# A change to a kernel

A Trainium2 kernel in raw Bass. Each change is traced through the code before it is run; then its result is given, and at the end why.

## The inputs

From the reference program:

~~~python
D_MODEL = 1024
BATCH = 1
SEQ = 512
DEPTH = 1
GRID_W = 64
CTX_LEN = 256
EPS = 1e-6
N_MOD = 6
F32 = jnp.float32
GLA_HEADS = 4
GLA_DK = 128
GLA_DV = 256
GLA_QK = GLA_HEADS * GLA_DK
GLA_V = GLA_HEADS * GLA_DV
GLA_RANK = 16
GLA_TAU = 16.0
GLA_CHUNK = 64
FNET_GROUPS = 4
FNET_WIDTH = D_MODEL
FNET_GROUP_DIM = FNET_WIDTH // FNET_GROUPS
SSD_INNER = 2 * D_MODEL
SSD_HEADDIM = 64
SSD_HEADS = SSD_INNER // SSD_HEADDIM
SSD_GROUPS = 4
SSD_STATE = 128
SSD_CONV = 5
SSD_CONV_DIM = SSD_INNER + 2 * SSD_GROUPS * SSD_STATE
SSD_CHUNK = 64
N_EXPERTS = 16
N_EXPERT_GROUPS = 4
EXPERTS_PER_GROUP = N_EXPERTS // N_EXPERT_GROUPS
TOP_K = 2
D_FF_EXPERT = 512
PROJ_SIZES = (
    GLA_QK,
    GLA_QK,
    GLA_V,
    GLA_V,
    GLA_RANK,
    GLA_RANK,
    FNET_WIDTH,
    SSD_INNER,
    SSD_CONV_DIM,
    SSD_HEADS,
    SSD_HEADS,
    D_MODEL,
    D_MODEL,
    D_MODEL,
)
D_IN_PROJ = sum(PROJ_SIZES)
kernel_name = 'hybrid_gla_fnet_ssd_moe_diffusion_trunk'
~~~

The reference program's inputs, by name, type and shape:

~~~text
x: float32 [1, 512, 1024]
c: float32 [1, 1024]
ctx: float32 [1, 256, 1024]
c_ctx: float32 [1024]
ada_w: float32 [1, 1024, 6144]
ada_b: float32 [1, 6144]
norm1_g: float32 [1, 1024]
norm2_g: float32 [1, 1024]
w_in: float32 [1, 1024, 12384]
gla_a_w: float32 [1, 2, 16, 512]
gla_a_b: float32 [1, 2, 512]
gla_norm_g: float32 [1, 256]
gla_proj: float32 [1, 1024, 1024]
fnet_proj: float32 [1, 1024, 1024]
ssd_conv_w: float32 [1, 5, 3072]
ssd_conv_b: float32 [1, 3072]
ssd_dt_bias: float32 [1, 2, 32]
ssd_a_log: float32 [1, 2, 32]
ssd_d: float32 [1, 32]
ssd_norm_g: float32 [1, 2048]
ssd_proj: float32 [1, 2048, 1024]
w_out: float32 [1, 1024, 1024]
router_w: float32 [1024, 16]
router_b: float32 [16]
exp_w1: float32 [1, 16, 1024, 512]
exp_w3: float32 [1, 16, 1024, 512]
exp_w2: float32 [1, 16, 512, 1024]
final_g: float32 [1024]
~~~

## The kernel

This version passes the check below. Parts that the changes do not touch are left out, as marked.

~~~python
from contextlib import ExitStack
import numpy as np
import concourse.bass as bass
from concourse import mybir
F32 = mybir.dt.float32
BF16 = mybir.dt.bfloat16
I32 = mybir.dt.int32
ALU = mybir.AluOpType
ACT = mybir.ActivationFunctionType
AX = mybir.AxisListType
P = 128
D = 1024
# ... lines 13 to 16 left out
TL = T // P
# ... lines 18 to 30 left out
NE, NG, EPG, FF = 16, 4, 4, 512
# ... lines 32 to 41 left out
ROWS_A_TILE = 32
NQ = P // ROWS_A_TILE
HF = FF // NQ
DQ = D // NQ
BATCH = 2
RING = 2 * BATCH
XTILES = 2 * T // ROWS_A_TILE + 2 * NE + 4 * BATCH
# ... lines 49 to 56 left out
ROWS, NROW = spans([("dt_bias", 2 * SH), ("a_log", 2 * SH), ("ssd_d", SH), ("router_b", NE),
                    ("first16", NE), ("first4", NG), ("filled_tiles", T // ROWS_A_TILE - 1)])
SQ, NSQ = spans([("ident", P), ("upto", P), ("from", P), ("ones", P)])
def build(nc, a, out):
    with ExitStack() as ctx:
# ... lines 62 to 65 left out
        psum = ctx.enter_context(nc.psum_tensor("psum", [P, 8 * 512], F32))
# ... lines 67 to 145 left out
        S = [alloc(GW) for _ in range(2)]
# ... lines 147 to 245 left out
        g2q = alloc(DQ)
        XT = alloc(KD, ROWS_A_TILE)
# ... lines 248 to 252 left out
        xs_next = view(top[0], (KD, ROWS_A_TILE))
        score = alloc(TL, NE)
        route_b = alloc(NE)
        earlier = alloc(EPG, EPG)
        twos = alloc(NE)
        sel = alloc(TL, NE)
        ra = alloc(2, TL, NE)
        gs3 = alloc(TL * NG, 3)
        hi2 = alloc(TL * NG, 2)
        rb = alloc(3, TL, NG)
        rank4 = alloc(TL, NE)
        oh = alloc(2, TL, NE)
        slot_of = alloc(TL, NE)
        total = alloc(NE)
        cnt = alloc(NE)
        over = alloc(NE, T // ROWS_A_TILE - 2)
        ntile = alloc(NE)
        first_tile = alloc(NE + 2)
        first_tile_i = alloc(NE + 2).bitcast(I32)
        share = alloc(2, TL)
        xidx = alloc(2 * TL).bitcast(I32)
        xrow = alloc(RING * DQ)
        sg = alloc(HF)
        hg = alloc(HF)
# ... lines 277 to 284 stand in the diff
        wmem = [[alloc(8 * 512) for _ in range(3)], ring,
                [view(phase_base, (8 * 512,)), view(phase_base + 8 * 512, (8 * 512,)), alloc(8 * 512)]]
        NW = len(wmem)
        pos2 = wmem[2][2].rearrange("p (t d) -> p t d", t=TL)
        w13 = [view(off, (2, KD, FF)) for off in (wset0, 0, phase_base)]
        yback = view(wset0, (2 * TL, D))
        v_off = gate_top + GH * T + GH * NT
        oT = view(v_off, (KD, T))
        zeros = yT[:, 12:14, :].rearrange("p a b -> p (a b)")
        slots = nc.dram_tensor("slots", [XTILES * ROWS_A_TILE, D], F32).ap()
        decay_rows = nc.dram_tensor("decay_rows", [2 * SH, T], F32).ap()
        full = [sem(f"bank{b}_full") for b in range(8)]
        free = [sem(f"bank{b}_free") for b in range(8)]
        strip_in = [sem(f"strip{s}_in") for s in range(NS)]
        made = {}
        def S_(name):
            if name not in made:
                made[name] = sem(name)
            return made[name]
        turn = [0] * 8
        owner = [None] * 8
        place = {}
        nxt = {}
        def bank(key):
            b, n, _ = place[key]
            return psum[:, b * 512:(b + n) * 512]
# ... lines 311 to 314 left out
        def open_(pe, key, n=1, lo=0, hi=8):
            b = nxt.get((lo, hi), lo)
            if b + n > hi:
                b = lo
            nxt[(lo, hi)] = b + n if b + n < hi else lo
            for o in dict.fromkeys(owner[b:b + n]):
                if o is not None:
                    pe.wait_ge(*is_free(o))
            assert key not in place, key
            place[key] = (b, n, turn[b])
            turn[b] += 1
            owner[b:b + n] = [key] * n
            return bank(key)
# ... lines 328 to 346 left out
        def w_cols(w, c0, n=512, r0=0, rows=D):
            return w[r0:r0 + rows, c0:c0 + n].rearrange("(k p) n -> p k n", p=P)
        def full_strip(pe, w, c0, n=512, r0=0, rows=D):
            k = rows // P
            slot = strip(pe, [(lambda s: s[:, 0:k * n].rearrange("p (k n) -> p k n", k=k), w_cols(w, c0, n, r0, rows))])
# ... lines 352 to 354 left out
        ORDER = ([0, 1, 2, 3, 4, 5], [1, 0, 5, 4, 3, 2])
# ... lines 356 to 385 left out
        def x_turn(pe, g, m, at):
            pe.wait_ge(S_("xc_ready"), g * 4 + m + 1)
            for half in range(2):
                key = ("xtok", g, m, half)
                ps = open_(pe, key, 1, *at[half])
                for t in range(3):
                    tt = half * 3 + t
# ... lines 393 to 404 left out
        def _(pe):
# ... lines 406 to 487 left out
            def ada_strip(s):
# ... lines 489 to 491 left out
                for half in range(2):
                    for q in range(4):
                        k = half * 4 + q
                        ins = mmul(ps[32 * q:32 * q + 32, :], cpad[:, k, :], slot[:, k, :], start=(half == 0), stop=(half == 1))
# ... lines 496 to 506 left out
            def turn_rows(t):
                pe.wait_ge(S_("x_normed"), t + 1)
                for half in range(2):
                    key = ("hx", t, half)
                    ps = open_(pe, key)
                    for i in range(4):
                        k = half * 4 + i
                        ins = nc.tensor.transpose(ps[:, i * P:(i + 1) * P], xs[:, t, k * P:(k + 1) * P], ident)
                    ins.then_inc(is_full(key)[0], 1)
            def spread_pos(t, b):
                ps = open_(pe, ("pos", t), 1, b, b + 1)
                for h in range(2):
                    r = t * P // GRID_W + h
                    ins = mmul(ps[h * GRID_W:(h + 1) * GRID_W, :], ident[0:T // GRID_W, r:r + 1].to_broadcast([T // GRID_W, GRID_W]),
# ... lines 521 to 617 left out
            for g in range(SG):
# ... lines 619 to 622 left out
                for m in range(4):
                    project_T(slot, m, hT, ("x", g, m), True, *x_at[m])
                    strip_used(("x", g, m))
                    if m == 0:
                        pe.wait_ge(S_("BT_ready"), g + 1)
                        for half in range(2):
                            key = ("Btok", g, half)
                            ps = open_(pe, key, 1, *btok_at[half])
                            for t in range(3):
                                tt = half * 3 + t
# ... lines 633 to 657 left out
                def rows_of(d, h):
                    key = ("R", g, d, h)
# ... lines 660 to 662 left out
                    mmul(ps[:, :], selb[0:3 * SH, hh:hh + 1].to_broadcast([3 * SH, P]),
# ... lines 664 to 820 left out
            for h in range(GH):
                for d in range(2):
# ... lines 823 to 831 left out
                    for half in range(2):
                        key = ("ekT", n, half)
                        ps = open_(pe, key, 1, 4, 8)
                        for t in range(3):
                            ins = nc.tensor.transpose(ps[:, t * P:(t + 1) * P], ek[:, half * 3 + t, :], ident)
# ... lines 837 to 966 left out
            for name, c0 in (("g1", 2 * KD), ("g2", 5 * KD)):
                for j in range(2):
                    key = (name, j)
                    ps = open_(pe, key)
                    for i in range(4):
                        m = c0 + j * 4 + i
                        ins = mmul(ps[:, i * P:(i + 1) * P], mod[:, m, 0:1].to_broadcast([P, P]), ident,
# ... lines 974 to 1021 left out
            for k in range(KD):
                ins = mmul(ps[:, 0:NE], mod[:, 3 * KD + k, 0:1].to_broadcast([P, P]), rw[:, k, :],
# ... lines 1024 to 1031 left out
            turn_part(1, 2)
            route(1)
            out_part(slot, 1, 3)
            strip_used(("wo", 1, TL - 1))
            route(2)
            turn_part(1, 3)
            route(3)
            warm = open_(pe, ("warm",), 1, 0, 1)
            def keep_on(n):
                for _ in range(n):
                    mmul(warm[:, 0:P], ident, ident, start=True, stop=True)
            keep_on(16)
            pe.wait_ge(S_("picked"), 1)
            picks = slot_of.rearrange("p t e -> p (t e)")
            ps = open_(pe, ("total",), 1, 5, 6)
            mmul(ps[:, 0:TL * NE], ones, picks, start=True, stop=True).then_inc(is_full(("total",))[0], 1)
            ps = open_(pe, ("rank",), 1, 6, 7)
            ins = mmul(ps[:, 0:TL * NE], mask[0], picks, start=True, stop=False)
            for t in range(1, TL):
                ins = mmul(ps[:, t * NE:TL * NE], ones, picks[:, 0:(TL - t) * NE], start=False, stop=(t == TL - 1))
            ins.then_inc(is_full(("rank",))[0], 1)
            keep_on(6)
            R = ROWS_A_TILE
# ... lines 1055 to 1067 stand in the diff
                if not (isinstance(j, int) and j == 0):
                    pe.wait_ge(S_("he_ready"), j)
                    pe.sem_inc(S_("pe_passed"), 1)
                pe.wait_ge(S_("x_ready"), j + 1)
                pe.sem_inc(S_("pe_passed"), 1)
                by_q = w13[p].rearrange("p w k (j q c) -> p w k j q c", q=NQ, c=R)
                for k in range(KD):
                    for q in range(NQ):
                        ins = mmul(psU[q * R:(q + 1) * R, 0:2 * HF].rearrange("r (w j c) -> r w j c", w=2, c=R), XT[:, k, :],
                                   by_q[:, :, k, :, q, :], start=(k == 0), stop=(k == KD - 1))
                ins.then_inc(S_("u_full"), 1)
            def down(p, j):
                w2 = wmem[p][2].rearrange("p (k n) -> p k n", k=NQ)
                pe.wait_ge(S_("y_ready"), j + 1)
                pe.sem_inc(S_("pe_passed"), 1)
                pe.wait_ge(S_("heT_ready"), j + 1)
                pe.sem_inc(S_("pe_passed"), 1)
                for k in range(NQ):
                    for q in range(NQ):
                        ins = mmul(psD[q * R:(q + 1) * R, 0:DQ], heT[:, k, :],
                                   w2[:, k, q * DQ:(q + 1) * DQ], start=(k == 0), stop=(k == NQ - 1))
                ins.then_inc(S_("down_full"), 1)
            def tile(p, j, p_before):
                up(p, j)
                down(p_before, j - 1)
            def bound(e, least):
                at = first_tile_i[0:1, e:e + 1] if isinstance(e, int) else first_tile_i[0:1, bass.ds(e, 1)]
                return pe.value_load(at, min_val=least, max_val=XTILES)
            def expert(e, lo, p, p_before, arrived):
                pe.wait_ge(S_("w_in%d" % p), arrived)
                pe.sem_inc(S_("pe_passed"), 1)
                up(p, lo)
                hi = bound(e + 1, 4)
                down(p_before, lo - 1)
# ... lines 1102 to 1112 stand in the diff
                lo = bound(trio * NW + 1, 2)
                for i in range(NW):
                    p = (i + 1) % NW
                    lo = expert(trio * NW + i + 1, lo, p, i, trio * 48 + (96 if p == 0 else 48))
            n = bound(NE, 2 * NE)
            down(0, n - 1)
        @block.sync
        def _(sp):
            sp.dma_start(col, a["cols"]).then_inc(S_("cols_in"), 16)
            for n, (pieces, _, slot) in enumerate(strips):
                before = strip_before(n, slot)
                if pieces and before >= 0:
                    sp.wait_ge(*strip_over(before))
                for dst, src in pieces:
                    sp.dma_start(dst(ring[slot]), src).then_inc(strip_in[slot], 16)
                if n == 0:
                    sp.dma_start(row, a["rows"]).then_inc(S_("rows_in"), 16)
            def weights(e, p, names):
                for name in names:
                    src = a[name][0, e] if isinstance(e, int) else a[name][0, bass.ds(e, 1), :, :].rearrange("o r n -> (o r) n")
                    k = FF // P if name == "exp_w2" else KD
                    i = ("exp_w1", "exp_w3", "exp_w2").index(name)
                    sp.dma_start(wmem[p][i].rearrange("p (k n) -> p k n", k=k), src.rearrange("(k p) n -> p k n", p=P))\
# ... lines 1136 to 1151 left out
            def renew(e, p):
                used = sp.value_load(first_tile_i[0:1, e - 2:e - 1] if isinstance(e, int) else first_tile_i[0:1, bass.ds(e - 2, 1)],
                                     min_val=1, max_val=XTILES)
# ... lines 1155 to 1167 left out
        def _(act):
            run = nc.scalar.activation
            n_ = [0]
            def step(ins):
                n_[0] += 1
                ins.then_inc(S_("act_step"), 1)
                act.wait_ge(S_("act_step"), n_[0])
# ... lines 1175 to 1184 left out
            def rows_out(t):
                for half in range(2):
                    key = ("hx", t, half)
                    act.wait_ge(*is_full(key))
                    run(hT[:, 4 * half:4 * half + 4, t * P:(t + 1) * P], bank(key).rearrange("p (k t) -> p k t", t=P), ACT.Copy)\
                        .then_inc(is_free(key)[0], 1)
            def mod_out(s):
                key = ("modrow", s)
                act.wait_ge(*is_full(key))
                run(modrow[:, s * 512:(s + 1) * 512], bank(key)[:, :], ACT.Copy).then_inc(is_free(key)[0], 1)
# ... lines 1195 to 1221 left out
            run(dtT[:, C:NT], ps[0:2 * SH, 0:T], ACT.Copy)
            run(dtT[:, 0:C], ps[0:2 * SH, T:NT], ACT.Copy)
            run(lr2[2 * SH:NSM, C:NT], ps[2 * SH:NSM, 0:T], ACT.Copy)
            run(lr2[2 * SH:NSM, 0:C], ps[2 * SH:NSM, T:NT], ACT.Copy).then_inc(is_free(key)[0], 1)
# ... lines 1226 to 1229 left out
            def raw_evac(key, rn):
# ... lines 1231 to 1235 left out
                if key[0] != "C":
                    step(run(dst[:, 2:2 + C], ps[:, T:T + C], ACT.Copy))
                run(dst[:, LAT:LAT + T], ps[:, 0:T], ACT.Copy).then_inc(is_free(key)[0], 1)
            def p1_out(name, tmp):
# ... lines 1240 to 1244 left out
                run(by_half(tmp[0]), by_half(bank((name, "a"))), ACT.Copy).then_inc(S_("p1_out"), 1)
            def c11_out(name, dst, kind=ACT.Copy):
# ... lines 1247 to 1254 left out
            for g in range(SG):
# ... lines 1256 to 1277 left out
                def xtok_evac(m):
# ... lines 1279 to 1281 left out
                    for half in range(2):
                        key = ("xtok", g, m, half)
                        act.wait_ge(*is_full(key))
                        ps = bank(key)
                        run(xtok[:, half * 3:half * 3 + 3, m * P:(m + 1) * P],
                                 ps[:, 0:3 * P].rearrange("p (t n) -> p t n", t=3), ACT.Copy).then_inc(is_free(key)[0], 1)
# ... lines 1288 to 1297 left out
                for m in range(4):
                    raw_evac(("x", g, m), g * 6 + 2 + m)
                    if m == 0:
                        for half in range(2):
                            key = ("Btok", g, half)
# ... lines 1303 to 1305 left out
                            run(Btok[:, half * 3:half * 3 + 3, :], bank(key)[:, 0:3 * P].rearrange("p (t n) -> p t n", t=3),
                                ACT.Copy).then_inc(is_free(key)[0], 1)
                        if g == 0:
                            act.wait_ge(*is_full(("acsT", 0)))
                            ps = bank(("acsT", 0)).bitcast(BF16)
                            run(rowsT[0:3 * SH, :, :], ps[0:3 * SH, :].rearrange("p (d t) -> p d t", d=2), ACT.Copy)\
# ... lines 1312 to 1326 left out
                def spread(g, d):
                    if d:
                        act.wait_ge(S_("xc_ready"), g * 4 + 4)
                    for h in range(2):
                        r0 = d * SH + g * HPG + h
                        act.dma_start(E[d][h * SHD:(h + 1) * SHD, :, :],
                                      decay_rows[r0:r0 + HPG - 1:2, :].unsqueeze(0).to_broadcast([SHD, HPG // 2, T]))\
# ... lines 1334 to 1338 left out
                for d in range(2):
                    for h in range(HPG):
                        n = (g * 2 + d) * HPG + h
                        act.wait_ge(*is_free(("R", g, d, h)))
# ... lines 1343 to 1387 left out
            for i in range(2):
                act.wait_ge(*is_full(("kc", i)))
                run(kT[:, 2 * i:2 * i + 2, 0:C], by_half(bank(("kc", i))), ACT.Copy).then_inc(is_free(("kc", i))[0], 1)
            def side_evac(key):
                act.wait_ge(*is_full(key))
                dst = vtok[:, key[2], key[1] * 512:(key[1] + 1) * 512] if key[0] == "v" else gateT[:, key[1], :]
                run(dst, bank(key)[:, :], ACT.Copy).then_inc(is_free(key)[0], 1)
# ... lines 1395 to 1404 left out
            for n in range(8):
# ... lines 1406 to 1413 left out
                for half in range(2):
                    key = ("ekT", n, half)
                    act.wait_ge(*is_full(key))
                    ps = bank(key)
                    run(ekT[:, half * 3:half * 3 + 3, :], ps[:, 0:3 * P].rearrange("p (t n) -> p t n", t=3),
                             ACT.Copy).then_inc(is_free(key)[0], 1)
# ... lines 1420 to 1478 left out
            for g in range(NG4):
                for name, dst in (("ue", ueT), ("uo", uoT)):
# ... lines 1481 to 1483 left out
                    run(dst[:, g, :], bank(key)[:, 0:n], ACT.Copy).then_inc(is_free(key)[0], 1)
            act.wait_ge(*is_full(("ue_mid",)))
            run(ue_mid[0:NG4, :], bank(("ue_mid",))[0:NG4, 0:E1], ACT.Copy).then_inc(is_free(("ue_mid",))[0], 1)
# ... lines 1487 to 1490 left out
            for r in range(2):
                act.wait_ge(*is_full(("Ao", r)))
                run(Ao[:, r, :], bank(("Ao", r))[:, :], ACT.Copy).then_inc(is_free(("Ao", r))[0], 1)
            for r in range(3):
# ... lines 1495 to 1497 left out
                run(dst.rearrange("p (i c) -> p i c", i=2),
                    bank(("Ae", r))[0:n, :].rearrange("p (i c) -> p i c", i=2)[:, :, 0:2 * C1], ACT.Copy)\
                    .then_inc(is_free(("Ae", r))[0], 1)
            for g in range(NG4):
                act.wait_ge(*is_full(("fo", g)))
                run(fyO[:, g, :], bank(("fo", g))[:, 0:E1], ACT.Copy).then_inc(is_free(("fo", g))[0], 1)
            for g in range(NG4 + 1):
                act.wait_ge(*is_full(("fe", g)))
                n, dst = (P, fyE[:, g, :]) if g < NG4 else (NG4, fyE0[0:NG4, :])
                run(dst, bank(("fe", g))[0:n, 0:E1], ACT.Copy).then_inc(is_free(("fe", g))[0], 1)
            run(small[:, 54:55], ones[:, 0:1], ACT.Sqrt)
            def x1_square(j, t):
                n = j * TL + t
                act.wait_ge(S_("x1_ready"), n + 1)
                if n:
                    act.wait_ge(S_("x_ss"), TT + n)
                run(junk2[:, 0:512], xr[:, t, j * 512:(j + 1) * 512], ACT.Square, accum_out=small[:, n:n + 1])\
                    .then_inc(S_("x_ss"), 1)
            def x1_turned(j, t):
                key = ("x1T", j, t)
                act.wait_ge(*is_full(key))
                run(x1T[:, 4 * j:4 * j + 4, t * P:(t + 1) * P], bank(key).rearrange("p (k t) -> p k t", t=P), ACT.Copy)\
                    .then_inc(is_free(key)[0], 1)
            for j in range(2):
                for t in range(TL):
                    x1_square(j, t)
                    x1_turned(j, t)
            act.dma_start(frow, a["final_row"]).then_inc(S_("frow_in"), 16)
            act.wait_ge(S_("x_var"), TT + 2)
            run(small[:, 16:16 + TL], small[:, 8:8 + TL], ACT.Sqrt).then_inc(S_("x_std"), 1)
            act.wait_ge(S_("logits"), 1)
            run(score, score, ACT.Sigmoid).then_inc(S_("scored"), 1)
            for t in range(TL):
                run(yo[:, t, :].rearrange("p (q j c) -> p j q c", q=NQ, c=ROWS_A_TILE),
# ... lines 1532 to 1551 stand in the diff
                dst = slots[bass.ds(last * (BATCH * ROWS_A_TILE), BATCH * ROWS_A_TILE), q * DQ:(q + 1) * DQ]
                act.dma_start(dst.rearrange("(i r) c -> r i c", i=BATCH),
                              ysb[q * ROWS_A_TILE:(q + 1) * ROWS_A_TILE, bass.ds((last & 1) * (BATCH * DQ), BATCH * DQ)]
# ... lines 1555 to 1560 stand in the diff
                    act.wait_ge(S_("x_ss"), TT + 2 * TL + t)
                run(junk2, xr[:, t, :], ACT.Square, accum_out=small[:, 32 + t:33 + t]).then_inc(S_("x_ss"), 1)
                act.wait_ge(S_("x_var"), TT + 2 + t + 1)
                run(small[:, 48 + t:49 + t], small[:, 40 + t:41 + t], ACT.Sqrt).then_inc(S_("x_std"), 1)
        @block.vector
        def _(dve):
            v = nc.vector
            n_ = [0]
            def step(ins):
                n_[0] += 1
                ins.then_inc(S_("dve_step"), 1)
                dve.wait_ge(S_("dve_step"), n_[0])
            ada_done = [0]
            def ada_sum(n):
                for q in range(ada_done[0], min(ada_done[0] + n, 8 * KD)):
                    s, k = 4 + q // KD, q % KD
                    slot, acc, c = ada_slot[s % 2], ada_acc[s % NA], c_("c")
                    if k == 0:
                        dve.wait_ge(S_("ada_in%d" % (s % 2)), 16 * ((s - 4) // 2 + 1))
                        if s >= 4 + NA:
                            dve.wait_ge(S_("ada_turned"), s - 3 - NA)
                        ins = v.tensor_scalar(acc, slot[:, 0, :], c[:, 0:1], None, ALU.mult)
                    else:
# ... lines 1584 to 1616 left out
            v.tensor_tensor(mod[:, 0:16, :], bank(key)[:, 0:32].rearrange("p (m j) -> p m j", j=2),
                            c_("ada_b")[:, 0:16].unsqueeze(2).to_broadcast([P, 16, 2]), ALU.add)\
# ... lines 1619 to 1626 left out
            for t in range(TC, TT):
                for half in range(2):
                    dve.wait_ge(*is_free(("hx", t, half)))
# ... lines 1630 to 1646 left out
            v.tensor_tensor(x_, ps[:, 0:TT * 64].rearrange("p (t h) -> p t h", t=TT),
                                 r_("dt_bias").unsqueeze(1).to_broadcast([P, TT, 64]), ALU.add).then_inc(is_free(("dt",))[0], 1)
# ... lines 1649 to 1657 left out
            v.scalar_tensor_tensor(tmpd[0], dt, -1.0, nega.unsqueeze(1).to_broadcast([P, TT, 64]),
# ... lines 1659 to 1783 left out
            for d in range(2):
                far, near = ORDER[d][0:2]
                hs = slice(d * SH, (d + 1) * SH)
                ins = v.tensor_tensor(wend[:, far, hs], wend[:, far, hs], eend[:, near, hs], ALU.mult)
# ... lines 1788 to 1799 left out
            for g in range(SG):
# ... lines 1801 to 1841 left out
                def exponents(d, h):
                    n = (g * 2 + d) * HPG + h
                    at = d * SH + g * HPG + h
                    key = ("R", g, d, h)
# ... lines 1846 to 2011 left out
            def decays(n, i):
# ... lines 2013 to 2032 left out
                else:
                    ref = pc[:, :, P // 2:P // 2 + 1]
                    step(v.tensor_tensor(dd, pc[:, :, 1:P + 1] if d == 0 else pc[:, :, 0:P],
                                         ref.to_broadcast([P, TT, P]), ALU.subtract))
# ... lines 2037 to 2053 left out
            for h in range(GH):
                for d in range(2):
# ... lines 2056 to 2073 left out
                    v.tensor_tensor(sc, ps[:, :].rearrange("p (c l) -> p c l", c=TL),
                                         mask[d].unsqueeze(1).to_broadcast([P, TL, P]), ALU.mult).then_inc(is_free(key)[0], 1)
# ... lines 2076 to 2115 left out
            for c in range(TL):
                o = otok[:, c, :].rearrange("p (h q) -> p h q", h=GH)
                ins = v.tensor_tensor(o, o, gss[:, c, :].unsqueeze(2).to_broadcast([P, GH, GDV]), ALU.mult)
# ... lines 2119 to 2236 left out
            for name in ("g1", "g2"):
                for j in range(2):
# ... lines 2239 to 2241 left out
                    else:
                        for q in range(2):
                            rows = slice((2 * j + q) * ROWS_A_TILE, (2 * j + q + 1) * ROWS_A_TILE)
                            ins = v.tensor_copy(g2q[rows, :], bank((name, j))[rows, q * DQ:(q + 1) * DQ])
                    ins.then_inc(is_free((name, j))[0], 1)
            for j in range(2):
                dve.wait_ge(*is_free(("g1", j)))
                dve.wait_ge(*is_free(("g2", j)))
            for m in range(KD):
                key = ("pb", m)
                dve.wait_ge(S_("gb_ready"), 3 * (m // 4 + 1))
                dve.wait_ge(*is_free(("gb%d" % (m // 4), "a")))
                dve.wait_ge(*is_full(key))
                ps = bank(key)
                v.tensor_copy(Zg[:, 0:E1], ps[:, 512:512 + E1]).then_inc(S_("odd_out"), 1)
                dve.wait_ge(S_("odd_out"), m + 1)
                step(v.tensor_tensor(Zb[:, 0:E1], ps[:, 0:E1], Zg[:, 0:E1], ALU.add))
                v.tensor_tensor(Zb[:, T - 1:H:-1], ps[:, 1:H], Zg[:, 1:H], ALU.subtract).then_inc(is_free(key)[0], 1)
                dve.wait_ge(*is_free(key))
                step(v.tensor_tensor(Zg, Zb, gateT[:, m, :], ALU.mult))
                v.tensor_tensor(mT[:, m, :], mT[:, m, :], Zg, ALU.add).then_inc(S_("mT_ready"), 1)
                dve.wait_ge(S_("mT_ready"), m + 1)
            dve.wait_ge(S_("rw_in"), 16)
            v.tensor_tensor(rwa, rw, modA[:, 2, :].unsqueeze(2).to_broadcast([P, KD, NE]), ALU.mult).then_inc(S_("rw_scaled"), 1)
            first4 = r_("first4")
# ... lines 2267 to 2273 stand in the diff
            for j in range(2):
                for t in range(TL):
                    key = ("wo", j, t)
                    dve.wait_ge(*is_full(key))
                    ps = bank(key)
                    sl = slice(j * 512, (j + 1) * 512)
                    v.tensor_tensor(yo[:, t, sl], ps[:, :], g1row[:, sl], ALU.mult).then_inc(is_free(key)[0], 1)
                    dve.wait_ge(*is_free(key))
                    v.tensor_tensor(xr[:, t, sl], xr[:, t, sl], yo[:, t, sl], ALU.add).then_inc(S_("x1_ready"), 1)
            key = ("route_b",)
            dve.wait_ge(*is_full(key))
            v.tensor_copy(route_b, bank(key)[:, 0:NE]).then_inc(is_free(key)[0], 1)
            dve.wait_ge(*is_free(key))
            dve.wait_ge(S_("x_ss"), TT + 2 * TL)
            step(v.tensor_tensor(small[:, 28:28 + TL], small[:, 0:TL], small[:, TL:2 * TL], ALU.add))
            v.tensor_scalar(small[:, 8:8 + TL], small[:, 28:28 + TL], 1.0 / D, EPS, ALU.mult, ALU.add).then_inc(S_("x_var"), 1)
            dve.wait_ge(S_("x_std"), TT + 2)
            step(v.reciprocal(small[:, 24:24 + TL], small[:, 16:16 + TL]))
            G = TL * NG
            key = ("route",)
            dve.wait_ge(*is_full(key))
            over_e = lambda x: x.unsqueeze(2).to_broadcast([P, TL, NE])
            over_t = lambda x: x.unsqueeze(1).to_broadcast([P, TL, NE])
# ... lines 2297 to 2304 left out
            mine, other = q.unsqueeze(3).to_broadcast(in_group), q.unsqueeze(2).to_broadcast(in_group)
# ... lines 2306 to 2313 left out
            v.tensor_tensor(beats[:, :, :, EPG:], other, mine, ALU.is_equal)
            step(v.tensor_reduce(red, gs, AX.X, ALU.max))
            step(v.tensor_tensor(found, gs, red.unsqueeze(2).to_broadcast(groups), ALU.is_equal))
            v.tensor_tensor(beats[:, :, :, EPG:], beats[:, :, :, EPG:], earlier.unsqueeze(1).to_broadcast(in_group), ALU.mult)
            step(v.tensor_tensor(found, found, r_("first4").unsqueeze(1).to_broadcast(groups), ALU.mult))
            step(v.tensor_reduce(red, found, AX.X, ALU.max))
            v.tensor_reduce(rank4.rearrange("p t (g e) -> p (t g) e", g=NG), beats, AX.X, ALU.add)
            step(v.tensor_tensor(best, found, red.unsqueeze(2).to_broadcast(groups), ALU.is_equal))
            v.scalar_tensor_tensor(slot_of.rearrange("p t (g e) -> p (t g) e", g=NG),
                                   rank4.rearrange("p t (g e) -> p (t g) e", g=NG), 2.0,
                                   best.rearrange("p t g -> p (t g)").unsqueeze(2).to_broadcast([P, G, EPG]),
# ... lines 2325 to 2327 left out
            step(v.tensor_reduce(red, ra[:, 0], AX.X, ALU.max))
            step(v.tensor_tensor(oh[:, 0], ra[:, 0], over_e(red), ALU.is_equal))
            step(v.tensor_tensor(oh[:, 1], slot_of, oh[:, 0], ALU.subtract))
            key = ("total",)
            dve.wait_ge(*is_full(key))
            v.tensor_reduce(total, bank(key)[:, 0:TL * NE].rearrange("p (t e) -> p e t", t=TL), AX.X, ALU.add)\
                .then_inc(is_free(key)[0], 1)
            dve.wait_ge(*is_free(key))
            more = T // ROWS_A_TILE - 2
            step(v.tensor_tensor(over, total.unsqueeze(2).to_broadcast([P, NE, more]),
                                 r_("filled_tiles")[:, 1:].unsqueeze(1).to_broadcast([P, NE, more]), ALU.is_gt))
            step(v.tensor_reduce(ntile, over, AX.X, ALU.add))
            step(v.tensor_tensor_scan(first_tile[:, 1:NE + 1], twos, ntile, 0.0, ALU.add, ALU.add))
            v.tensor_copy(first_tile_i, first_tile).then_inc(S_("tiles_known"), 1)
            step(v.tensor_scalar(cnt, first_tile[:, 0:NE], float(ROWS_A_TILE), -1.0, ALU.mult, ALU.add))
            key = ("rank",)
            dve.wait_ge(*is_full(key))
            v.tensor_tensor(sel, bank(key)[:, 0:TL * NE].rearrange("p (t e) -> p t e", t=TL), over_t(cnt), ALU.add)\
                .then_inc(is_free(key)[0], 1)
            dve.wait_ge(*is_free(key))
            both = lambda x: x.unsqueeze(1).to_broadcast([P, 2, TL, NE])
            step(v.tensor_tensor(ra, oh, both(sel), ALU.mult))
            step(v.tensor_reduce(share, ra, AX.X, ALU.add))
# ... lines 2351 to 2359 stand in the diff
            step(v.reciprocal(small[:, 60:60 + TL], red))
            step(v.tensor_tensor(share, share, small[:, 60:60 + TL].unsqueeze(1).to_broadcast([P, 2, TL]), ALU.mult))
            R = ROWS_A_TILE
            psU, psX, psD = bank(("U",)), bank(("X",)), bank(("D",))
            v.memset(ysb, 0.0).then_inc(S_("y_ready"), 1)
            over_rows = lambda x: x.unsqueeze(2).to_broadcast([P, KD, R])
            A2 = over_rows(modA[:, 2, :])
            B2 = over_rows(mod[:, 3 * KD:4 * KD, 0])
            flat = lambda x: x.rearrange("p k r -> p (k r)")
            def take_x(n, src):
                v.transpose(flat(xs_next), src).then_inc(S_("x_taken"), 1)
                dve.wait_ge(S_("x_taken"), n + 1)
                v.tensor_tensor(xs_next, xs_next, A2, ALU.mult).then_inc(S_("x_scaled"), 1)
            def give_x(n):
                dve.wait_ge(S_("x_scaled"), n + 1)
                v.tensor_tensor(XT, xs_next, B2, ALU.add).then_inc(S_("x_ready"), 1)
            def gate_up(j):
                dve.wait_ge(S_("g_ready"), j + 1)
                v.tensor_tensor(hg, sg, psU[:, HF:2 * HF], ALU.mult).then_inc(S_("he_ready"), 1)
            def turn_h(j):
                dve.wait_ge(S_("he_ready"), j + 1)
                v.transpose(heT.rearrange("p q r -> p (q r)"), hg).then_inc(S_("heT_ready"), 1)
            def out_rows(done):
                dve.wait_ge(S_("y_sent"), ((done + BATCH - 1) // BATCH) * (16 * NQ))
                v.tensor_tensor(ysb[:, bass.ds(((done + RING - 1) & (RING - 1)) * DQ, DQ)], psD[:, 0:DQ], g2q, ALU.mult)\
                    .then_inc(S_("y_ready"), 1)
            dve.wait_ge(S_("x_picked"), 2)
            take_x(0, psX[:, 0:DQ])
            give_x(0)
            dve.wait_ge(S_("x_ready"), 1)
            take_x(1, psX[:, DQ:2 * DQ])
            dve.wait_ge(S_("u_full"), 1)
            give_x(1)
# ... lines 2393 to 2400 stand in the diff
                give_x(j + 1)
                gate_up(j)
                dve.wait_ge(S_("down_full"), j)
# ... lines 2404 to 2410 stand in the diff
            def add_expert(i, t):
                dve.wait_ge(S_("y_back%d%d" % (i, t)), 16)
                return v.scalar_tensor_tensor(xr[:, t, :], yback[:, i * TL + t, :], share[:, i, t:t + 1], xr[:, t, :],
                                              ALU.mult, ALU.add)
            def scale_out(t):
                dve.wait_ge(S_("x_std"), TT + 2 + t + 1)
                step(v.reciprocal(small[:, 24 + t:25 + t], small[:, 48 + t:49 + t]))
                v.scalar_tensor_tensor(yo[:, t, :], xr[:, t, :], small[:, 24 + t:25 + t], frow, ALU.mult, ALU.mult)\
                    .then_inc(S_("out_ready"), 1)
            for t in range(TL):
                step(add_expert(0, t))
            dve.wait_ge(S_("frow_in"), 16)
            for t in range(TL + 1):
                if t < TL:
                    add_expert(1, t).then_inc(S_("x2_ready"), 1)
                if t:
                    scale_out(t - 1)
                if t < TL:
                    dve.wait_ge(S_("x_ss"), TT + 2 * TL + t + 1)
                    v.tensor_scalar(small[:, 40 + t:41 + t], small[:, 32 + t:33 + t], 1.0 / D, EPS, ALU.mult, ALU.add)\
                        .then_inc(S_("x_var"), 1)
        @block.gpsimd
        def _(pool):
            R = ROWS_A_TILE
# ... lines 2435 to 2438 left out
            pool.dma_start(slots.rearrange("(n p) d -> p n d", p=P),
                           zeros.unsqueeze(1).to_broadcast([P, XTILES * R // P, D])).then_inc(S_("x_zeroed"), 16)
# ... lines 2441 to 2453 left out
            for g in range(SG):
                def make_xw(d, i):
# ... lines 2456 to 2461 left out
                    g_.tensor_tensor(heads(xw[i % 2]), heads(xtok[:, t, :]),
                                     wend[:, t, hs:hs + HPG].unsqueeze(2).to_broadcast([P, HPG, SHD]),
                                     ALU.mult).then_inc(S_("xw_ready"), 1)
                def make_xdt(d, b):
# ... lines 2466 to 2471 left out
                    g_.tensor_tensor(pair(xdt), pair(xtok[:, TC:TT, :]),
                                     dt[:, TC:TT, hs:hs + 2].unsqueeze(3).to_broadcast([P, TL, 2, SHD]),
                                     ALU.mult).then_inc(S_("xdt_ready"), 1)
                def scale_state(d, i):
                    pool.wait_ge(*is_free(("kv", g, d, i - 1)))
                    hs = d * SH + g * HPG
                    g_.tensor_tensor(heads(Send), heads(S[(i - 1) % 2]),
                                     eend[:, ORDER[d][i], hs:hs + HPG].unsqueeze(2).to_broadcast([P, HPG, SHD]),
# ... lines 2480 to 2508 left out
                    if h in (1, 3, 5):
                        make_xdt(1, h // 2 + 1)
            pool.wait_ge(*is_full(("y", SG - 1)))
            for s in range(4, 12):
                if s >= 6:
                    pool.wait_ge(S_("ada_summed"), s - 5)
                pool.dma_start(ada_slot[s % 2], w_cols(ada_w, s * 512)).then_inc(S_("ada_in%d" % (s % 2)), 16)
            pool.wait_ge(S_("phase_done"), ENG * 2)
            g_.iota(mirror, [[FG, NG4]], base=FG - 1, channel_multiplier=-1).then_inc(S_("mirror_made"), 1)
            pool.wait_ge(S_("mirror_made"), 1)
            pool.wait_ge(*is_full(("ue_mid",)))
            for g in range(NG4):
                pool.indirect_dma_start(pm[:, g, :], None, a["fnet_proj"][0],
                                        bass.IndirectOffsetOnAxis(mirror[:, g:g + 1], 0)).then_inc(S_("p_mirrored"), 16)
            pool.wait_ge(S_("x_zeroed"), 16)
            pool.wait_ge(S_("slots_known"), 1)
            pool.wait_ge(S_("x1_normed"), TL)
            for i in range(2):
                for t in range(TL):
                    pool.indirect_dma_start(slots[:, :],
                                            bass.IndirectOffsetOnAxis(xidx[:, i * TL + t:i * TL + t + 1], 0),
                                            yo[:, t, :], None).then_inc(S_("x_sent%d" % i), 16)
            for i in range(2):
# ... lines 2532 to 2546 stand in the diff
                    pool.wait_ge(S_("y_sent"), 16 * NQ)
                send_y(XTILES // BATCH - 2 + i)
# ... lines 2549 to 2557 stand in the diff
            pool.wait_ge(S_("y_sent"), nb * (16 * NQ) + 16 * NQ)
            def fetch_y(i):
                for t in range(TL):
                    pool.indirect_dma_start(yback[:, i * TL + t, :], None, slots[:, :],
                                            bass.IndirectOffsetOnAxis(xidx[:, i * TL + t:i * TL + t + 1], 0))\
                        .then_inc(S_("y_back%d%d" % (i, t)), 16)
            pool.wait_ge(S_("u_full"), n)
            pool.sem_inc(S_("pool_passed"), 1)
            fetch_y(0)
# ... lines 2567 to 2573 stand in the diff
    freqs = np.exp(-np.log(10000.0) * np.arange(quarter, dtype=np.float32) / quarter).astype(np.float32)
    ar = (t // GRID_W).astype(np.float32)[:, None] * freqs
    ac = (t % GRID_W).astype(np.float32)[:, None] * freqs
    return np.concatenate([np.sin(ar), np.cos(ar), np.sin(ac), np.cos(ac)], axis=-1).astype(np.float32)
def constants():
    i = np.arange(P)
    squares = np.concatenate([np.eye(P), i[:, None] <= i[None, :], i[:, None] >= i[None, :], np.ones((P, P))], axis=1)
    k = np.arange(T)
    h = np.arange(T // 2)
    time = np.concatenate([np.cos(2 * np.pi * np.outer(h, k) / T), np.sin(2 * np.pi * np.outer(h, k) / T)])
    time[T // 2] = np.cos(np.pi * k)
    ang = 2 * np.pi * np.outer(np.arange(FG), np.arange(FG)) / FG
    unit = 1.0 / np.sqrt(T * FG)
    return {
        "squares": squares.astype(np.float32),
        "sel": np.tile(np.eye(SH), (3, 1)).astype(np.float32),
        "pos": grid_positions(),
        "dft_time": time.astype(np.float32),
        "dft_cos": (unit * np.cos(ang)).astype(np.float32),
        "dft_sin": (-unit * np.sin(ang)).astype(np.float32),
    }
def kernel(**inputs):
    import concourse.bacc as bacc
# ... lines 2597 to 2601 left out
    both = np.stack([v["c"][0].reshape(KD, P), v["c_ctx"].reshape(KD, P)], axis=1).reshape(2 * KD, P).T
# ... lines 2603 to 2606 left out
    rows = np.concatenate([v["ssd_dt_bias"][0].reshape(-1), v["ssd_a_log"][0].reshape(-1), v["ssd_d"][0],
                           v["router_b"], np.arange(NE, 0, -1, dtype=f), np.arange(NG, 0, -1, dtype=f),
                           ROWS_A_TILE * np.arange(1, T // ROWS_A_TILE, dtype=f)])
    arrays = {"cols": cols, "rows": np.broadcast_to(rows, (P, NROW)), "final_row": np.broadcast_to(v["final_g"], (P, D))}
# ... lines 2611 to 2624 left out
~~~

## The check

Each version is built for the chip and then run in the instruction-level simulator with its race detector on. The run must end, and the outputs must be finite and agree with the reference within bounds. A version can fail by a data race, a semaphore race, a deadlock, NaN or inf, wrong values, a read of memory that it has not written, or a refusal by the build. The simulator fills memory that was never written with NaN and refuses most reads of bytes that still belong to an earlier tile.

## Change 1, to the kernel above

~~~diff
--- before.py
+++ after.py
@@ -277,8 +277,9 @@
         xq = alloc(DQ)
         heT = alloc(NQ, ROWS_A_TILE)
         marks = xq.rearrange("p (t s) -> p t s", t=TL)
-        places = heT.rearrange("p q r -> p (q r)")[:, 0:2 * ROWS_A_TILE]
+        places = heT.rearrange("p q r -> p (q r)")
         ysb = alloc(RING * DQ)
+        marks2, marks_b = [xrow[:, i * DQ:(i + 1) * DQ].rearrange("p (t s) -> p t s", t=TL) for i in range(2)]
         junk2 = xrow
         beats = ysb[:, 0:TL * NG * EPG * 2 * EPG].rearrange("p (g e f) -> p g e f", e=EPG, f=2 * EPG)
         wset0 = top[0]
@@ -1055,13 +1056,12 @@
             psU = open_(pe, ("U",), 1, 1, 2)
             psX = open_(pe, ("X",), 1, 2, 3)
             psD = open_(pe, ("D",), 1, 3, 4)
-            def pick_x():
-                pe.wait_ge(S_("x1_normed"), TL)
-                pe.wait_ge(S_("marked"), 1)
+            psX2 = open_(pe, ("X2",), 1, 4, 5)
+            def pick_x(rows, where):
                 for n in range(2):
                     for t in range(TL):
                         for q in range(NQ):
-                            ins = mmul(psX[q * R:(q + 1) * R, n * DQ:(n + 1) * DQ], marks[:, t, n * R:(n + 1) * R],
+                            ins = mmul(rows[q * R:(q + 1) * R, n * DQ:(n + 1) * DQ], where[:, t, n * R:(n + 1) * R],
                                        yo[:, t, q * DQ:(q + 1) * DQ], start=(t == 0), stop=(t == TL - 1))
                     ins.then_inc(S_("x_picked"), 1)
             def up(p, j):
@@ -1102,11 +1102,15 @@
                 with pe.Fori(lo + 1, hi) as j:
                     tile(p, j, p)
                 return hi
-            pick_x()
+            pe.wait_ge(S_("x1_normed"), TL)
+            pe.wait_ge(S_("marked"), 1)
+            pick_x(psX, marks)
             pe.wait_ge(S_("tiles_known"), 1)
             hi = bound(1, 2)
             pe.wait_ge(S_("w_in0"), 48)
             up(0, 0)
+            pe.wait_ge(S_("marked"), 2)
+            pick_x(psX2, marks2)
             with pe.Fori(1, hi) as j:
                 tile(0, j, 0)
             with pe.Fori(0, NE // NW) as trio:
@@ -1532,20 +1536,29 @@
                     xr[:, t, :].rearrange("p (j q c) -> p j q c", q=NQ, c=ROWS_A_TILE), ACT.Copy,
                     scale=small[:, 24 + t:25 + t]).then_inc(S_("x1_normed"), 1)
             act.wait_ge(S_("tiles_known"), 1)
-            n = act.value_load(first_tile_i[0:1, NE:NE + 1], min_val=1, max_val=XTILES - 4)
+            n = act.value_load(first_tile_i[0:1, NE:NE + 1], min_val=1, max_val=XTILES - 4 * BATCH)
+            R = ROWS_A_TILE
             def gate(j):
                 act.wait_ge(S_("u_full"), j + 1)
                 run(sg, bank(("U",))[:, 0:HF], ACT.Silu).then_inc(S_("g_ready"), 1)
+            def load_x(j):
+                for q in range(NQ):
+                    act.dma_start(xrow[q * R:(q + 1) * R, bass.ds((j & (RING - 1)) * DQ, DQ)],
+                                  slots[bass.ds(j * R, R), q * DQ:(q + 1) * DQ]).then_inc(S_("xrow_in"), 16)
             gate(0)
-            act.wait_ge(S_("x_picked"), 2)
-            act.wait_ge(S_("xrow_in"), 16 * NQ)
-            run(xq, xrow[:, 2 * DQ:3 * DQ], ACT.Copy).then_inc(S_("xq_ready"), 1)
+            act.wait_ge(S_("x_picked"), 4)
+            run(xq, bank(("X2",))[:, DQ:2 * DQ], ACT.Copy).then_inc(S_("xq_ready"), 1)
+            for i in range(2):
+                act.wait_ge(S_("x_sent%d" % i), 16 * TL)
+            load_x(4)
+            load_x(5)
             with act.Fori(1, n) as j:
+                load_x(j + 5)
                 act.wait_ge(S_("he_ready"), j)
                 gate(j)
-                act.wait_ge(S_("x_taken"), j + 2)
-                act.wait_ge(S_("xrow_in"), ((j + 2) // BATCH) * (16 * NQ))
-                run(xq, xrow[:, bass.ds(((j + 2) & (RING - 1)) * DQ, DQ)], ACT.Copy).then_inc(S_("xq_ready"), 1)
+                act.wait_ge(S_("x_taken"), j + 3)
+                act.wait_ge(S_("xrow_in"), j * (16 * NQ))
+                run(xq, xrow[:, bass.ds(((j + 3) & (RING - 1)) * DQ, DQ)], ACT.Copy).then_inc(S_("xq_ready"), 1)
             last = (n - 1) // BATCH
             act.wait_ge(S_("y_ready"), n + 1)
             for q in range(NQ):
@@ -1555,6 +1568,7 @@
                               .rearrange("r (i c) -> r i c", c=DQ)).then_inc(S_("y_last"), 16)
             run(small[:, 54:55], ones[:, 0:1], ACT.Sqrt)
             act.wait_ge(S_("xq_ready"), n)
+            act.wait_ge(S_("xrow_in"), (n + 1) * (16 * NQ))
             for t in range(TL):
                 act.wait_ge(S_("x2_ready"), t + 1)
                 if t:
@@ -2267,7 +2281,7 @@
             step(v.tensor_tensor(earlier, first4.unsqueeze(1).to_broadcast([P, EPG, EPG]),
                                  first4.unsqueeze(2).to_broadcast([P, EPG, EPG]), ALU.is_gt))
             v.memset(twos, 2.0)
-            for i in range(2):
+            for i in range(4):
                 v.tensor_tensor_scan(places[:, i * ROWS_A_TILE:(i + 1) * ROWS_A_TILE], ones[:, 0:ROWS_A_TILE],
                                      ones[:, 0:ROWS_A_TILE], float(i * ROWS_A_TILE - 1), ALU.mult, ALU.add)
             step(v.memset(first_tile, 0.0))
@@ -2351,9 +2365,14 @@
             v.tensor_copy(xidx, share.rearrange("p i t -> p (i t)")).then_inc(S_("slots_known"), 1)
             dve.wait_ge(S_("slots_known"), 1)
             n_places = [P, TL, 2 * ROWS_A_TILE]
-            v.tensor_tensor(marks, share[:, 0, :].unsqueeze(2).to_broadcast(n_places),
-                            places.unsqueeze(1).to_broadcast(n_places), ALU.is_equal).then_inc(S_("marked"), 1)
-            dve.wait_ge(S_("marked"), 1)
+            near, next_ = [places[:, i * 2 * ROWS_A_TILE:(i + 1) * 2 * ROWS_A_TILE].unsqueeze(1).to_broadcast(n_places)
+                           for i in range(2)]
+            v.tensor_tensor(marks, share[:, 0, :].unsqueeze(2).to_broadcast(n_places), near, ALU.is_equal)\
+                .then_inc(S_("marked"), 1)
+            step(v.tensor_tensor(marks2, share[:, 0, :].unsqueeze(2).to_broadcast(n_places), next_, ALU.is_equal))
+            step(v.tensor_tensor(marks_b, share[:, 1, :].unsqueeze(2).to_broadcast(n_places), next_, ALU.is_equal))
+            v.tensor_tensor(marks2, marks2, marks_b, ALU.add).then_inc(S_("marked"), 1)
+            dve.wait_ge(S_("marked"), 2)
             step(v.tensor_tensor(ra, oh, both(score), ALU.mult))
             step(v.tensor_reduce(share, ra, AX.X, ALU.add))
             step(v.tensor_tensor(red, share[:, 0, :], share[:, 1, :], ALU.add))
@@ -2393,8 +2412,8 @@
             gate_up(0)
             turn_h(0)
             dve.wait_ge(S_("x_ready"), 2)
-            dve.wait_ge(S_("xq_ready"), 1)
-            take_x(2, xq)
+            dve.wait_ge(S_("x_picked"), 4)
+            take_x(2, bank(("X2",))[:, 0:DQ])
             n = dve.value_load(first_tile_i[0:1, NE:NE + 1], min_val=2 * NE, max_val=XTILES)
             with dve.Fori(1, n) as j:
                 dve.wait_ge(S_("u_full"), j + 1)
@@ -2404,7 +2423,7 @@
                 turn_h(j)
                 out_rows(j)
                 dve.wait_ge(S_("x_ready"), j + 2)
-                dve.wait_ge(S_("xq_ready"), j + 1)
+                dve.wait_ge(S_("xq_ready"), j)
                 take_x(j + 2, xq)
             dve.wait_ge(S_("down_full"), n)
             out_rows(n)
@@ -2532,15 +2551,10 @@
                 pool.wait_ge(S_("x_sent%d" % i), 16 * TL)
             half = lambda ring, b: ring[:, bass.ds((b & 1) * (BATCH * DQ), BATCH * DQ)]
             rows = lambda b: slots[bass.ds(b * (BATCH * R), BATCH * R), :]
-            def load_x(b):
-                for q in range(NQ):
-                    pool.dma_start(half(xrow, b)[q * R:(q + 1) * R, :].rearrange("r (i c) -> r i c", c=DQ),
-                                   rows(b)[:, q * DQ:(q + 1) * DQ].rearrange("(i r) c -> r i c", i=BATCH)).then_inc(S_("xrow_in"), 16)
             def send_y(b):
                 for q in range(NQ):
                     pool.dma_start(rows(b)[:, q * DQ:(q + 1) * DQ].rearrange("(i r) c -> r i c", i=BATCH),
                                    half(ysb, b)[q * R:(q + 1) * R, :].rearrange("r (i c) -> r i c", c=DQ)).then_inc(S_("y_sent"), 16)
-            load_x(1)
             pool.wait_ge(S_("y_ready"), 1)
             for i in range(2):
                 if i:
@@ -2549,9 +2563,6 @@
             n = pool.value_load(first_tile_i[0:1, NE:NE + 1], min_val=NE, max_val=XTILES - 3 * BATCH)
             nb = (n + (BATCH - 1)) // BATCH
             with pool.Fori(0, nb - 1) as b:
-                pool.wait_ge(S_("x_taken"), b * BATCH + BATCH)
-                pool.wait_ge(S_("xrow_in"), b * (16 * NQ) + 16 * NQ)
-                load_x(b + 2)
                 pool.wait_ge(S_("y_ready"), b * BATCH + BATCH + 1)
                 pool.wait_ge(S_("y_sent"), b * (16 * NQ) + 2 * 16 * NQ)
                 send_y(b)
@@ -2567,7 +2578,6 @@
             pool.wait_ge(S_("y_last"), 16 * NQ)
             pool.sem_inc(S_("pool_passed"), 1)
             fetch_y(1)
-            pool.wait_ge(S_("xrow_in"), nb * (16 * NQ))
 def grid_positions():
     t = np.arange(T)
     quarter = D // 4
~~~

### Trace

1. Hunks in order.
- Allocation: `places` widens from 64 to all 128 columns of `heT`; `marks2` and `marks_b` alias `xrow` slots 0 and 1.
- PE open: adds `X2` on bank 4 and parameterises `pick_x`.
- PE start: a second `pick_x` after `up(0, 0)`, taking `x_picked` to 4.
- ACT: bound 64 for `n`; `load_x` moves here, one tile per call; `xq` is fed three tiles ahead; the waits on `x_taken` and `xrow_in` change.
- ACT tail: a wait for `(n + 1) * 64`.
- DVE: four scans, `marked` to 2, tile 2 from `X2`, and `xq_ready` by `j`.
- Pool: its `load_x` and the `xrow_in` waits go.

2. Sizes. `heT` is 4 * 32 = 128 floats, and four scans of 32 fill it, with seeds -1, 31, 63, 95. `next_` takes columns 64 to 127, which hold places 64..127. `marks2` is 256 floats viewed as [4, 64], the size of one ring slot. No new space is allocated.

3. Does anything still write `xrow` when `marks2` is made? `junk2[:, 0:512]` is written by `x1_square` and covers slots 0 and 1. DVE passes `dve.wait_ge(S_("x_ss"), TT + 2 * TL)` well before the marks, so all eight squares are done. Closed. `marks_b` is waited by `step`, and the final add raises `marked` to 2. PE waits for 2 before it reads `marks2`.

4. Values. Tiles 0 and 1 are expert 0's, by first choice only in the old code. Tiles 2 and 3 can hold tokens of expert 0 or expert 1, so both shares are compared. `first16` picks the lowest index first among equals, so an expert 1 token can have expert 0 as its other choice, and the two marks cover both cases. A token matching both shares in tiles 2 and 3 would have them at two different slots, giving separate ones. With the sum as stationary operand, `psX2[q*32..]` gets the rows of tiles 2 and 3. Both halves of each bank quadrant have their own group, n=0 completed before n=1 starts, so a second clear of the written bits does no harm.

5. Can the start deadlock? PE runs `pick_x(psX, marks)`, DVE takes tile 0 at `x_picked` 2 and gives `x_ready` 1, then `up(0,0)` runs. The second pick needs `marked` 2, already sent earlier in DVE's program. ACT passes `gate(0)` at `u_full` 1, then waits for `x_picked` 4. No cycle.

6. Bank 4 after `x_picked` 4. ACT runs `run(xq, bank(("X2",))[:, DQ:2 * DQ], ACT.Copy)`. DVE runs `take_x(2, bank(("X2",))[:, 0:DQ])`. DVE's waits before it are `g_ready` 1, `he_ready`, `x_ready` 2 and `x_picked` 4; none follows ACT's copy. ACT waits for nothing from DVE's take. The old `xq_ready` wait went away. These are two reads of all four quadrants of one bank, released by the same increment. The Trainium skill's PSUM page says that ScalarE and VectorE reads of one bank and quadrant collide, disjoint columns included. This is a true hazard; whether the detector reports read against read cannot be told from the printed lines.

7. `xq` handoff. ACT overwrites the marks in `xq` after `x_picked` 4, so the first pick has read them. For j=1 DVE waits for `xq_ready` 1 and takes tile 3, setting `x_taken` to 4. ACT at j=1 waits for `x_taken` 4, then writes tile 4. At j=10 DVE needs 10 for tile 12; ACT had made that in trip 9 as count 10. Last trip n-1: DVE takes tile n+1, `x_taken` n+2, which is what ACT waits for. The counts agree.

8. Ring reuse. `load_x(4)` and `load_x(5)` write slots 0 and 1 after `x_picked` 4, which implies both marks are finished. In trip j, `load_x(j + 5)` writes slot (j+1)&3, last read for tile j+1 in trip j-2. Its `xq_ready` j-1 lets DVE take tile j+1, giving `x_taken` j+2, which ACT waited for in trip j-1. The overwrite is ordered, so that suspicion is gone.

9. Which increments meet ACT's wait on `xrow_in`? Each `load_x` issues four DMAs, 64 in all. Before the loop, tiles 4 and 5 are issued with no wait. Trip 1 issues tile 6, then `act.wait_ge(S_("xrow_in"), j * (16 * NQ))` asks for 64 and reads slot 0, tile 4. By then 192 units may be outstanding. Does the queue order them? The DMA page of the Trainium skill says completion is not FIFO per issuing engine, and that with two DMAs in flight on one semaphore the wait can pass on the later one's engines' increments before the earlier has landed. So parts of tiles 5 and 6 can supply the 64.

10. A middle trip: j=10 has issued tiles 4..15, 768 units, and waits for 640. Tiles 4 to 13 are meant, yet tiles 14 and 15 can contribute. Last trip: n-1 asks for (n-1)*64 out of (n+1)*64. Only the tail wait of (n+1)*64 is exact. The removed Pool code had `pool.wait_ge(S_("xrow_in"), b * (16 * NQ) + 16 * NQ)` before `load_x(b + 2)`, which kept one batch in flight. Nothing replaces it.

11. DRAM side. Both `x_sent` waits precede ACT's loads. Counts of `ntile` give at most 60 tiles for two full experts, so loads reach tile 64, below tile 68 where Pool's two dummy sends begin. At the bound of 64 the last load is tile 68, inside 72 tiles. `send_y(b)` writes tiles already consumed, provided that their loads had really landed.

12. Weighing. Deadlock, bounds and marks close. Two faults stand. The unordered bank reads of `X2` come earlier in time, but they are reads only. The shared `xrow_in` count is ambiguous in every loop trip and follows directly from the waits; the copy of `xrow` slot 0 can also read bytes still landing. The forecast is a semaphore race on `xrow_in` at trip 1, with a data race on bank 4 as the main alternative.

Verdict before the run: it fails with a semaphore race (chance of passing: 5 in 100).

### Result

The version failed with a data race.

~~~text
PsumBankConflict: PSUM bank conflict (core 0): Activation READ(psum) and the earlier DVE READ(psum) both use PSUM bank 4, partitions 0-31, and nothing orders them: the earlier instruction is DVE instruction #1292 and engine Activation is only synchronized with DVE instructions through #1286.
Prior Instruction I-9309 : DVE StreamTranspose wait:S[x_picked]>=4 out=[dt.float32@arena_set+32886:[[53100, 128], [1, 256]]] in=[dt.float32@psum_set+2048:[[4096, 128], [1, 256]]]  update:S[x_taken]++1
Current Instruction I-6275 : ACT Activation wait:S[x_picked]>=4 out=[dt.float32@arena_set+35178:[[53100, 128], [1, 256]]] in=[dt.float32@psum_set+2304:[[4096, 128], [1, 256]], 0, 1, 0] func=ActivationFunctionType.Copy  update:S[xq_ready]++1
~~~

## Trying a fix

Step 6 found this fault: the DVE transpose #1292 is `take_x(2, ...)`, the Activation is the copy into `xq`, and both wait only for `x_picked` 4 on bank 4. One must wait for the other. The shared `xrow_in` count of steps 9 and 10 must become exact too.

~~~diff
--- before.py
+++ after.py
@@ -1548,4 +1548,5 @@
             gate(0)
             act.wait_ge(S_("x_picked"), 4)
+            act.wait_ge(S_("x_taken"), 3)
             run(xq, bank(("X2",))[:, DQ:2 * DQ], ACT.Copy).then_inc(S_("xq_ready"), 1)
             for i in range(2):
@@ -1554,9 +1555,9 @@
             load_x(5)
             with act.Fori(1, n) as j:
-                load_x(j + 5)
                 act.wait_ge(S_("he_ready"), j)
                 gate(j)
                 act.wait_ge(S_("x_taken"), j + 3)
-                act.wait_ge(S_("xrow_in"), j * (16 * NQ))
+                act.wait_ge(S_("xrow_in"), (j + 1) * (16 * NQ))
+                load_x(j + 5)
                 run(xq, xrow[:, bass.ds(((j + 3) & (RING - 1)) * DQ, DQ)], ACT.Copy).then_inc(S_("xq_ready"), 1)
             last = (n - 1) // BATCH
~~~

`take_x(2)` raises `x_taken` to 3 without needing ACT's copy, so the bank reads are ordered without a cycle. In trip j tiles 4 to j+4 are issued, j+1 loads, and the wait takes all of them before tile j+5 is issued; the tail's (n + 1) * 64 still matches. The slot of tile j+5 was released earlier. The remaining risk is a fault in left-out lines or in the values picked for tiles 2 and 3. Chance of passing: 85 in 100.

The patched version passed the check.

The run confirms the patched version as a whole, simulated and not run on a chip. The wait for `x_taken` 3 cures the bank conflict. No run tested the `xrow_in` hunk alone. Given up are the overlap of the two bank reads and some prefetch: in the loop every load must land before the next is issued, so tile j + 5 is waited for in trip j + 1, though first read in trip j + 2.

## Why change 1 failed

The deciding rule is in the message and in the Trainium skill's PSUM page: two engines on one bank and quadrant must be ordered, even for two reads and for disjoint columns. Before the change ACT filled `xq` from `xrow`, and DVE took tile 2 from `xq` after `xq_ready` 1, so they shared no bank there. By the PSUM page a chip is exposed too: overlapping reads raise `PSUM_COLLISION` (status 1004), and mostly return wrong data.

The trace in hindsight. Step 6 found the exact pair and the lost wait, then left it open with "whether the detector reports read against read cannot be told from the printed lines". Step 12 demoted it because "they are reads only". The page cited in step 6 includes reads against reads, so that ranking was an unsupported assumption. Step 12 also noted that this pair comes earlier in time and yet ranked it second: the pair stands before either engine's loop, while the `xrow_in` wait is inside ACT's loop, after ACT's copy.

The counts of steps 9 and 10 hold: 192 issued against 64 in trip 1, and 768 against 640 in trip 10. That second fault is supported by the DMA page, but the failing run stopped before it could be reported, so the checker's view of it was not seen. The patched version does not have it: at the wait of trip j exactly j + 1 loads are issued and all are counted, and the tail waits for all n + 1.

To carry over. When a change lets two engines access the same quadrant of one PSUM bank, as here after the same semaphore value, look for a wait that orders one access after the other, since disjoint columns and read-only access do not excuse the pair.
